# A change to a kernel

A Trainium2 kernel in raw Bass. Each change is traced through the code before it is run; then its result is given, and at the end why.

## The inputs

From the reference program:

~~~python
D_MODEL = 1024
BATCH = 1
SEQ = 256
DEPTH = 1
PLE_DIM = 256
HEAD_DIM = 64
FOX_HEADS = 8
RWKV_HEADS = 8
FOX_WIDTH = FOX_HEADS * HEAD_DIM
RWKV_WIDTH = RWKV_HEADS * HEAD_DIM
MIX_WIDTH = FOX_WIDTH + RWKV_WIDTH
Q_BLOCK = 128
DECAY_LORA = 64
ICLR_LORA = 64
GATE_LORA = 128
FOX_IN = 4 * FOX_WIDTH + FOX_HEADS
RWKV_IN = 3 * RWKV_WIDTH + DECAY_LORA + ICLR_LORA + GATE_LORA
IN_WIDTH = FOX_IN + RWKV_IN
FOX_SPLIT_IDX = (FOX_WIDTH, 2 * FOX_WIDTH, 3 * FOX_WIDTH, 4 * FOX_WIDTH)
RWKV_SPLIT_IDX = (RWKV_WIDTH, 2 * RWKV_WIDTH, 3 * RWKV_WIDTH,
                  3 * RWKV_WIDTH + DECAY_LORA, 3 * RWKV_WIDTH + DECAY_LORA + ICLR_LORA)
N_EXPERTS = 32
TOP_K = 4
EXPERT_FF = 1024
SWIGLU_LIMIT = 7.0
SWIGLU_ALPHA = 1.702
MOE_BLOCK = 256
NORM_EPS = 1e-6
GN_EPS = 64e-5
kernel_name = "fox_rwkv7_hybrid_moe_ple_block"
~~~

The reference program's inputs, by name, type and shape:

~~~text
x: float32 [1, 256, 1024]
p: float32 [1, 1, 256, 256]
mix_norm: float32 [1, 1024]
w_in: float32 [1, 1024, 3848]
fox_f_bias: float32 [1, 8]
fox_q_norm: float32 [1, 64]
fox_k_norm: float32 [1, 64]
rwkv_mu: float32 [1, 1792]
rwkv_w0: float32 [1, 512]
rwkv_w2: float32 [1, 64, 512]
rwkv_a0: float32 [1, 512]
rwkv_a2: float32 [1, 64, 512]
rwkv_g2: float32 [1, 128, 512]
rwkv_k_k: float32 [1, 512]
rwkv_k_a: float32 [1, 512]
rwkv_r_k: float32 [1, 8, 64]
rwkv_ln_w: float32 [1, 512]
rwkv_ln_b: float32 [1, 512]
w_out: float32 [1, 1024, 1024]
moe_norm: float32 [1, 1024]
w_router: float32 [1, 1024, 32]
b_router: float32 [1, 32]
w_gu: float32 [1, 32, 1024, 2048]
b_gu: float32 [1, 32, 2048]
w_down: float32 [1, 32, 1024, 1024]
b_down: float32 [1, 32, 1024]
ple_norm: float32 [1, 1024]
w_ple_gate: float32 [1, 1024, 1024]
w_ple_proj: float32 [1, 256, 1024]
final_norm: float32 [1024]
~~~

## The kernel

This version passes the check below. Parts that the changes do not touch are left out, as marked.

~~~python
from contextlib import ExitStack
import concourse.bass as bass
from concourse import mybir
F32 = mybir.dt.float32
F16 = mybir.dt.float16
I32 = mybir.dt.int32
ALU = mybir.AluOpType
ACT = mybir.ActivationFunctionType
AX = mybir.AxisListType
P = 128
D = 1024
SEQ = 256
TB = SEQ // P
KD = D // P
PLE = 256
HD = 64
NHEAD = 8
NJ = NHEAD * HD // P
CH = 64
NC = SEQ // CH
NE = 32
TOPK = 4
FF = 1024
KF = FF // P
LIMIT = 7.0
SALPHA = 1.702
EPS = 1e-6
GN_EPS = 64e-5
DECAY = 0.6065306597126334
SLOTS = 64
NCH = SEQ // SLOTS
NITEM = NE + SEQ * TOPK // SLOTS
IW = NITEM + 1
NSLOT = 6
PW = 512
FAR = 1000.0
PLACE = (8, 9, 0, 1, 2, 10, 3, 6, 11, 7, 4, 5, 12, 13, 14)
NEXTRA = 3
NHALF = 7
PAD = -3.0e38
FOXW, RW0 = NHEAD * HD, 4 * NHEAD * HD + NHEAD
ZP = [(RW0 + 3 * FOXW, 256), (RW0 + FOXW, PW), (RW0, PW), (RW0 + 2 * FOXW, PW),
      (0, PW), (FOXW, PW), (3 * FOXW, PW), (2 * FOXW, PW)]
Z_PIECE = [0] * 2 + [1] * 4 + [2] * 4 + [3] * 4 + [4] * 4 + [5] * 4 + [6] * 4
NZ = len(Z_PIECE)
N_SHIFT = 14
Z_DONE = [2, 6, 10, 14, 18, 22, 26, NZ + 3]
def layout(spec):
    at, out = 0, {}
    for name, n in spec:
        out[name] = (at, at + n)
        at += n
    return out, at
CONST, NCONST = layout([("blk", P), ("inclT", CH), ("strictT", CH), ("m0", CH)]
# ... lines 55 to 58 left out
PARAM, NPARAM = layout([("mix", KD), ("moe", KD), ("ple", KD), ("mu", N_SHIFT), ("w0", NJ), ("a0", NJ), ("k_k", NJ),
                        ("k_a", NJ), ("r_k", NJ), ("ln_w", NJ), ("ln_b", NJ), ("qn", 1), ("kn", 1), ("fb", 1), ("ident", P)])
NPAIR = NHEAD // 2
LEVELS = range(1, 6)
ASIDE = ("zh", "qsq", "ffa", "fc", "qn", "kn", "ffe", "qexp", "kexp", "fg", "mx", "p", "pr", "wo")
MIX_ORDER = [("z", 18), ("z", 19), ("ma", 0), ("z", 20), ("aa", 0), ("z", 21), ("z", 26), ("zh", 22),
# ... lines 65 to 75 left out
PE_STEPS = ([f"hT{k}" for k in range(KD)] + ["z0", "z1"] + [f"z{n}" for n in range(2, 7)] + ["uwua"]
# ... lines 77 to 80 left out
ON_VECTOR = {"ma": ["at"], "aa": ["aa", "mq1", "cen"], "qsq": ["qsq"], "ffa": ["ffabs"], "fc": ["fc"],
             "qn": ["qn", "ksqf"], "kn": ["kn"]}
ON_SCALAR = {"qss": ["qln"], "kss": ["kln"], "qexp": ["qrs"], "kexp": ["krs"],
# ... lines 84 to 107 left out
DVE_STEPS = (["init", "hn0", "hn1"] + [f"hT{k}" for k in range(0, KD, 2)]
# ... lines 109 to 112 left out
ACT_STEPS = (["ssq0", "rstd0", "ssq1", "rstd1"] + [f"hT{k}" for k in range(1, KD, 2)]
# ... lines 114 to 116 left out
def fox_rwkv7_moe_ple(nc, t, out):
    with ExitStack() as ctx:
        def sb(name, shape, dt=F32):
            return ctx.enter_context(nc.sbuf_tensor(name, shape, dt))
        def sem(name):
            return ctx.enter_context(nc.semaphore(name))
        PS = ctx.enter_context(nc.psum_tensor("PS", [P, 8, 512], F32))
        PSF = PS[:, :, :].rearrange("p b n -> p (b n)")
# ... lines 125 to 129 left out
        B = sb("B", [P, 15, D])
        FG = sb("FG", [P, NJ, SEQ])
        FV = sb("FV", [P, TB, FOXW])
        rz = sb("rz", [P, 4, SEQ + 4])
        LZ = sb("LZ", [P, 2, SEQ])
# ... lines 135 to 138 left out
        S = sb("S", [P, 2, NJ * HD])
        XU = sb("XU", [P, 2, NJ * HD])
        WC = sb("WC", [P, NJ * NC])
# ... lines 142 to 144 left out
        EI = sb("EI", [1, 64], I32)
        RI = sb("RI", [P, IW, TB])
        GI = sb("GI", [P, IW, TB])
        bT = FG[:, 0:2, :].rearrange("p a b -> p (a b)")
        def c_(name):
            return con[:, CONST[name][0]:CONST[name][1]]
        def p_(name, i=0):
            a = PARAM[name][0] + i
            return prm[:, a:a + 1]
        ident = prm[:, PARAM["ident"][0]:PARAM["ident"][1]]
        def flat(i):
            return B[:, PLACE[i], :]
        def b4(i):
            return flat(i).rearrange("p (j t) -> p j t", j=NJ)
        def b16(i):
            return flat(i).rearrange("p (g c) -> p g c", g=NJ * NC)
        def q_at(k):
            return 13 if k < 5 else 4
        def half(h2):
            return slice(64 * h2, 64 * h2 + 64)
        def summed(dst, b0):
            return ([(slice(0, P), dst[:, 0:512], PS[:, b0, :])]
                    + [(half(h2), dst[half(h2), 512:1024], PS[half(1 - h2), b0 + 1, :]) for h2 in range(2)])
        def level_half(i, k, bit):
            return b16(i).rearrange("p g (a s b) -> p g a s b", s=2, b=1 << k)[:, :, :, bit, :]
        def bank(b, w=512):
            return PS[:, b, 0:w]
        def banks16(b):
            return PSF[:, b * 512:b * 512 + 1024].rearrange("p (g c) -> p g c", g=16)
        def two(b):
            return PSF[:, b * 512:b * 512 + 1024]
        xs = xq[:, :].rearrange("p (b d) -> p b d", b=TB)
        QT = xq[:, 0:D].rearrange("p (j t) -> p j t", j=NJ)
        KT = xq[:, D:2 * D].rearrange("p (j t) -> p j t", j=NJ)
        scale_x = [B[:, PLACE[b], 0:P] for b in range(TB)]
        AR = B[:, PLACE[10]:PLACE[10] + 2, :].rearrange("p a n -> p (a n)").rearrange("p (g s c) -> p g s c", g=16, s=2)
# ... lines 181 to 184 left out
        PP = B[:, 12, :].rearrange("p (b n) -> p b n", b=TB)
# ... lines 186 to 191 left out
        wproj1 = B[:, 13, 0:PW], B[:, 13, PW:2 * PW]
        centre = XU[:, 0, 0:CH]
        pTt = XU[:, :, :].rearrange("p a n -> p (a n)").rearrange("p (k t) -> p k t", k=2)
        ht2 = hT[:, :, :].rearrange("p a b -> p (a b)")
        dead = CONST["blk"][0]
# ... lines 197 to 200 left out
        NEARLY, KEPT_ITEM = len(early), 17
        e_g, e_s, e_l, e_act = (ht2[:, 512 * a:512 * a + 512] for a in range(4))
        fv2 = FV[:, :, :].rearrange("p a b -> p (a b)")
        tmp8 = fv2[0:8, 0:768].rearrange("p (s t) -> p s t", s=3)
        ff4 = fv2[:, 768:1024]
        def z_bank(n):
            return 3 if n == NZ else 2 if n == NZ + 2 else n % 4
        xT, aT = fv2[:, 0:512], fv2[:, 512:1024]
        PM = rzf[:, 0:TB * SLOTS].rearrange("p (b t) -> p b t", b=TB)
        PG = rzf[:, 128:128 + 2 * TB * SLOTS].rearrange("p (b t) -> p b t", b=TB)
        GTs = rzf[:, 512:768]
        LT = [rzf[:, 512 + b * P:512 + (b + 1) * P] for b in range(TB)]
        OHB = rzf[:, 768:768 + SLOTS]
        ysb = B[:, 14, 0:512]
        Xg = B[:, 14, 512:1024]
        LG = S[:, 1, 0:72].rearrange("p (b e) -> p b e", b=TB)
        LGR = S[:, 1, 72:144].rearrange("p (b e) -> p b e", b=TB)
        TOP = S[:, 1, 144:160].rearrange("p (b n) -> p b n", b=TB)
        CK = LZ[:, :, :].rearrange("p a b -> p (a b)")[:, 0:3 * P]
        SCORES = (0, 6, 0, 6)
        STATE_X, STATE_U, STATE_D, STATE_Y = (4 * 512 + SEQ * n for n in (0, 1, 0, 2))
        R = S[:, 0, :].rearrange("p (s e) -> p s e", e=NE)
        RR = aT.rearrange("p (s e) -> p s e", e=NE)
        RRT, GRT = lora[:, 0:SEQ], lora[:, SEQ:2 * SEQ]
        SEL4 = lora[:, 2 * SEQ:3 * SEQ].rearrange("p (b n) -> p b n", b=TB)
        OH = lora[:, 768:768 + IW]
        EF = lora[:, 848:848 + IW]
        s_x = [sem(f"x{b}_landed") for b in range(TB)]
        s_prm = sem("parameters_landed")
        s_in = sem("constants_landed")
        s_aux = sem("small_weights_landed")
        s_slot = [sem(f"slot{i}_landed") for i in range(NSLOT)]
        s_bd = sem("b_down_landed")
        s_x2 = sem("x_again_landed")
        s_bt = sem("expert_bias_landed")
        s_we = [sem(f"expert_piece{q}_landed") for q in range(6)]
        s_odd = [sem(f"odd_expert_piece{q}_landed") for q in range(3, 6)]
        s_early = sem("kept_item_first_rows_landed")
        s_kept = sem("kept_item_second_piece_landed")
        s_ple = sem("layer_projection_landed")
        s_ple1 = sem("layer_projection_second_half_landed")
        s_gate = [sem(f"gate_weights{q}_landed") for q in range(2)]
        s_gf = sem("final_gain_landed")
        s_pe = sem("tensor_steps_done")
        s_dve = sem("vector_steps_done")
        s_act = sem("scalar_steps_done")
# ... lines 247 to 270 left out
        def value(names):
            return {n: i + 1 for i, n in enumerate(names)}
        pe_at = value(PE_STEPS)
        dve_at, act_at = value(DVE_STEPS), value(ACT_STEPS)
        TPE_STEPS = ["s0", "s1", "pl1", "t00", "t01", "t10", "gate0", "t11", "gate1", "gate2", "gate3", "gate4"]
        TDVE_STEPS = ["x300", "x301", "hT00", "x310", "x311", "hT10", "half0", "half1",
                      "gp0", "x40", "gp1", "x41", "part0", "out00", "out01", "gp2", "x42", "gp3", "x43", "gain10", "sum1", "part1",
                      "gp4", "x44", "sq4", "out11"]
        TACT_STEPS = ["hT01", "sq00", "sq01", "ln0", "rstd0", "hT11", "sq10", "sq11", "ln1", "rstd1", "gate0", "sq0",
# ... lines 280 to 284 left out
        def finish(ins, who, name):
            names, s = tables[who]
            assert names[done[who]] == name, (who, names[done[who]], name)
            done[who] += 1
            ins.then_inc(s, 1)
        block = ctx.enter_context(nc.Block())
        @block.sync
        def _(sp):
# ... lines 293 to 295 left out
            def piece(n, src, cols):
                sp.dma_start(ring[:, n % NSLOT, 0:KD * cols], src).then_inc(s_slot[n % NSLOT], 16)
# ... lines 298 to 307 left out
            def first_item(q):
                sp.dma_start(ring[:, q, :], t["we"][0, q]).then_inc(s_we[q], 16)
            def after(n):
                sp.wait_ge(s_pe, pe_at[f"z{n}"])
# ... lines 312 to 328 left out
            sp.dma_start(xq[:, :], t["x"]).then_inc(s_x2, 16)
            sp.wait_ge(s_pe, pe_at[f"y{NC - 1}"])
            for a in range(2):
                sp.dma_start(extra[a], t["we"][1, 3 + a]).then_inc(s_odd[a], 16)
            sp.wait_ge(s_dve, dve_at[f"o{NPAIR - 1}"])
            sp.dma_start(bT, t["bT"]).then_inc(s_bt, 16)
            def rows_early(u, n=1):
                dst = early[u] if n == 1 else B[:, 13, :]
                sp.dma_start(dst, t["we"][KEPT_ITEM, 0, :, u * PW:(u + n) * PW]).then_inc(s_early, 16)
# ... lines 338 to 352 left out
            def place(q, odd):
                return extra[q - 3] if odd and q >= 3 else ring[:, q, :]
            def landed(q, odd):
                return s_odd[q - 3] if odd and q >= 3 else s_we[q]
            half = KD * PW // 2
            def front(n, dst, src):
                sp.wait_ge(s_half, n + 1)
                sp.dma_start(dst[:, 0:half], src[:, 0:half]).then_inc(s_front[n], 16)
            for q in range(6):
                dst, src = place(q, q < 3), t["we"][1 if q < 3 else 2, q]
                front(q, dst, src)
                sp.wait_ge(s_used, q + 1)
                sp.dma_start(dst[:, half:], src[:, half:]).then_inc(landed(q, q < 3), 16)
            sp.wait_ge(s_dve, dve_at["tabs"])
            pairs = sp.value_load(EI[0:1, NITEM + 2:NITEM + 3], min_val=NE // 2 - 2, max_val=NITEM // 2 - 2)
            last_pair = pairs + 1
            EARLY = 4
            def weights(i, a=0):
                return sp.value_load(EI[0:1, bass.ds(i + a, 1)], min_val=0, max_val=NE - 1)
            def load(e, q, odd):
                sp.dma_start(place(q, odd), t["we"][bass.ds(e, 1), q, :, :].rearrange("a p n -> (a p) n"))\
                    .then_inc(landed(q, odd), 16)
            def ahead(i, odd, halved=False):
                e, e_next = weights(i), weights(i, 1)
                for q in range(6):
                    if halved and q == 0:
                        front(6, ring[:, 0, :], t["we"][2, 0])
                        sp.wait_ge(s_used, 7)
                        sp.dma_start(ring[:, 0, half:], t["we"][2, 0, :, half:]).then_inc(s_we[0], 16)
                        continue
                    sp.wait_ge(s_used, 6 * i + (q - 5))
                    load(e if q < 3 else e_next, q, odd == (q < 3))
            def in_turn(i, odd, qs=range(6), kept_item=False):
                e = weights(i)
                for q in qs:
                    if kept_item and q == 1:
                        continue
                    sp.wait_ge(s_used, 6 * i + (q - 5 if q < 3 else q - 11))
                    if kept_item and q == 0:
                        sp.dma_start(ring[:, 0, NEARLY * PW:], t["we"][KEPT_ITEM, 0, :, NEARLY * PW:]).then_inc(s_we[0], 16)
                    else:
                        load(e, q, odd)
# ... lines 395 to 417 left out
            def store(b, q):
                sp.dma_start(out[:, b, q * PW:(q + 1) * PW], xs[:, b, q * PW:(q + 1) * PW]).then_inc(s_out, 16)
# ... lines 420 to 429 left out
        def _(pe):
            def fin(mm, name):
                finish(mm, "pe", name)
# ... lines 433 to 447 left out
            def z(n, halves=(0, 1)):
# ... lines 449 to 458 left out
                first = n >= NZ or n == 0 or Z_PIECE[n - 1] != piece
                if first and n != NZ:
                    pe.wait_ge(s_slot[piece % NSLOT], 16 * (piece // NSLOT + 1))
                if n == NZ:
                    pe.wait_ge(s_aux, 64)
                width = ZP[piece][1]
                w = ring[:, piece % NSLOT, 0:KD * width].rearrange("p (k c) -> p k c", k=KD)
                at = (n - Z_PIECE.index(piece)) * P if n < NZ else 0
                for k in range(4 * halves[0], 4 * halves[-1] + 4):
                    flags = dict(start=(k == 0), stop=(k == KD - 1))
                    if n == 0 and k % 2:
                        pe.wait_ge(s_act, act_at[f"hT{k}"])
                    elif n == 0:
                        pe.wait_ge(s_dve, dve_at[f"hT{k}"])
                    if n < NZ:
                        mm = pe.matmul(bank(z_bank(n), SEQ), w[:, k, at:at + P], hT[:, k, :], **flags)
                    elif n == NZ:
                        rows = slice(NE * (k % 4), NE * (k % 4) + NE)
                        four = wff[:, k // 4 * 4:k // 4 * 4 + 4, :].rearrange("p k n -> p (k n)")
                        mm = pe.matmul(PS[rows, z_bank(n), 0:SEQ], four, hT[:, k, :], start=(k < 4), stop=(k >= 4))
                    else:
                        b = n - NZ - 1
# ... lines 481 to 483 left out
            def sums(b0, src, name):
                for j in range(NJ // 2):
                    for turned in range(2):
                        for h2 in range(2):
                            i, o = half(h2), half(h2 ^ turned)
                            mm = pe.matmul(PS[o, b0 + turned, j * SEQ:(j + 1) * SEQ], blk[i, i], src[i, j + 2 * turned, :],
                                           start=True, stop=True)
                fin(mm, name)
# ... lines 492 to 509 left out
            pe.wait_ge(s_in, 16)
            sums(6, b4(7), "ssk")
            def per_head(*products, n=CH):
                for g in range(16):
                    for b0, lhs, rhs, turned in products:
                        for h2 in range(2):
                            f = PSF[half(h2 ^ turned), b0 * 512 + g * n:b0 * 512 + (g + 1) * n]
                            mm = pe.matmul(f, lhs(half(h2), g), rhs(half(h2), g), start=True, stop=True)
                return mm
            def eye(rows, g):
                return prm[rows, PARAM["ident"][0] + rows.start:PARAM["ident"][0] + rows.stop]
            def centred(rows, g):
                return centre[rows, :]
            def blocks(i):
                return lambda rows, g: b16(i)[rows, g, :]
# ... lines 525 to 527 left out
            pe.wait_ge(s_act, act_at["nk"])
            sums(6, b4(7), "bn")
            def columns(i, k, bit):
                return lambda rows, g: level_half(i, k, bit)[rows, g]
            def ar(s):
                return lambda rows, g: AR[rows, g, s, :]
            def masked(rows, g):
                return lora[rows, g * CH:(g + 1) * CH]
            def matrices(kind):
                if kind == "ma":
# ... lines 538 to 540 left out
                elif kind == "aa":
                    pe.wait_ge(s_dve, dve_at["at"])
                    fin(per_head((4, ar(0), blocks(4), 1), (6, blocks(4), ar(0), 0)), "aa0")
                elif kind == "ff":
# ... lines 545 to 554 left out
            def level(kind, k):
# ... lines 556 to 574 left out
                    elif k == 5:
                        pe.wait_ge(s_act, act_at[f"z{NZ - 1}"])
                        beside = ((0, blocks(1), ar(1), 0),)
                    fin(per_head((6, masked, blocks(8), 1), *beside), f"q{k}")
                elif kind == "t":
                    pe.wait_ge(s_act, act_at[f"q{k}"])
                    fin(per_head((6, blocks(14), columns(q_at(k), k, 0), 1), (7, blocks(q_at(k)), columns(14, k, 1), 0), n=CH // 2), f"t{k}")
                else:
                    pe.wait_ge(s_act, act_at[f"q{k}"])
                    fin(per_head((7, blocks(q_at(k)), columns(14, k, 1), 0), n=CH // 2), f"tt{k}")
            def heads(kind, j):
                both = [(2 * j + h2, slice(64 * h2, 64 * h2 + 64)) for h2 in range(2)]
                if kind == "sc":
                    b0 = SCORES[j]
                    if j == 0:
                        pe.wait_ge(s_dve, dve_at["fc"])
                        pe.wait_ge(s_dve, dve_at["kn"])
                        pe.wait_ge(s_dve, dve_at["mki"])
                    elif j == 1:
                        pe.wait_ge(s_act, act_at["q5"])
                        pe.wait_ge(s_dve, dve_at["tt5"])
                    for h2, (h, rows) in enumerate(both):
                        r = slice(rows.start, rows.start + 8)
                        a = CONST["delta"][0] + h
                        pe.matmul(PS[:, b0 + h2, 0:3 * P], con[r, a:a + 1].to_broadcast([8, P]), CK[r, :],
                                  start=True, stop=False, skip_group_check=True)
                    for b in range(TB):
                        for h2, (h, rows) in enumerate(both):
                            n = (b + 1) * P
                            mm = pe.matmul(PS[:, b0 + h2, b * P:b * P + n], QT[rows, j, b * P:(b + 1) * P], KT[rows, j, 0:n],
                                           start=False, stop=True, skip_group_check=True)
                elif kind == "pt":
                    pe.wait_ge(s_dve, dve_at[f"pr{j}"])
                    if j == 0:
                        pe.wait_ge(s_act, act_at[f"z{NZ + 1}"])
                        pe.wait_ge(s_act, act_at[f"z{NZ + 2}"])
                    else:
                        pe.wait_ge(s_dve, dve_at[f"o{j - 1}"])
                    for h2 in range(2):
                        for i in range(3):
                            a = 3 * h2 + i
                            mm = pe.transpose(PSF[:, 1024 + a * P:1024 + (a + 1) * P], att[j % 2][:, h2, i * P:(i + 1) * P], ident)
                else:
                    pe.wait_ge(s_act, act_at[f"pt{j}"])
                    for b, i in ((0, 0), (1, 1), (1, 2)):
                        for h2, (h, rows) in enumerate(both):
                            a = (3 * h2 + i) * P
                            mm = pe.matmul(PS[rows, 3, SEQ + b * P:SEQ + (b + 1) * P], FV[:, max(0, i - 1), h * HD:(h + 1) * HD],
                                           attT[:, a:a + P], start=(i < 2), stop=(i != 1))
                fin(mm, f"{kind}{j}")
            def state(kind, c):
                def both(at, pairs):
                    for j in range(NJ):
                        g = j * NC + c
                        for i, (lhs, rhs) in enumerate(pairs):
                            for h2 in range(2):
                                rows = half(h2)
                                mm = pe.matmul(PSF[rows, at + j * 64:at + (j + 1) * 64], lhs(rows, g, j), rhs(rows, g, j),
                                               start=(i == 0), stop=(i == len(pairs) - 1))
                    return mm
                def blk_(i):
                    return lambda rows, g, j: b16(i)[rows, g, :]
                def of(x, s):
                    return lambda rows, g, j: x[rows, s, j * 64:(j + 1) * 64]
                def ar_(s):
                    return lambda rows, g, j: AR[rows, g, s, :]
                if kind == "x":
                    if c == 0:
                        pe.wait_ge(s_dve, dve_at[f"tt{max(LEVELS)}"])
                        pe.wait_ge(s_act, act_at["bp"])
                    else:
                        pe.wait_ge(s_dve, dve_at[f"s{c - 1}"])
                    mm = both(STATE_X, [(ar_(0), of(S, c % 2))] * (c > 0) + [(blk_(2), blk_(3))])
                elif kind == "u":
                    pe.wait_ge(s_act, act_at[f"x{c}"])
                    mm = both(STATE_U, [(blk_(14), of(XU, 0))])
                elif kind == "d":
                    pe.wait_ge(s_dve, dve_at[f"u{c}"])
                    mm = both(STATE_D, [(blk_(6), of(XU, 1)), (blk_(7), blk_(3))])
                else:
                    pe.wait_ge(s_dve, dve_at[f"u{c}"])
                    if c:
                        pe.wait_ge(s_act, act_at[f"y{c - 1}"])
                    mm = both(STATE_Y, [(of(S, c % 2), ar_(1))] * (c > 0) + [(of(XU, 1), blk_(12)), (blk_(3), blk_(13))])
                fin(mm, f"{kind}{c}")
            def w_out(b, q, ks):
                w = ring[:, 4 + q, :].rearrange("p (k c) -> p k c", k=KD)
                for k in ks:
                    mm = pe.matmul(bank(2 * q + b), mixT[:, k, b * P:(b + 1) * P], w[:, k, :],
                                   start=(k == 0), stop=(k == KD - 1))
                return mm
            for kind, n in MIX_ORDER:
                if kind == "zh":
                    z(n, halves=(0,))
                elif kind == "wo":
                    if n == 0:
                        pe.wait_ge(s_slot[4], 32)
                        pe.wait_ge(s_dve, dve_at[f"o{NPAIR - 3}"])
                        w_out(0, 0, range(NJ - 2))
                    elif n == 1:
                        pe.wait_ge(s_dve, dve_at[f"o{NPAIR - 2}"])
                        w_out(0, 0, range(NJ - 2, NJ - 1))
                    else:
                        pe.wait_ge(s_slot[5], 32)
                        w_out(0, 1, range(NJ - 1))
# ... lines 680 to 685 left out
                elif kind in ("x", "u", "d", "y"):
                    state(kind, n)
                elif kind not in ASIDE:
                    matrices(kind)
            fox, rwkv = range(NJ), range(NJ, KD)
# ... lines 691 to 693 left out
            pe.wait_ge(s_dve, dve_at["vsq"])
            sums(6, b4(1), "var")
            w_out(1, 0, fox)
            w_out(1, 1, fox)
            def x_transposes(b, q):
                pe.wait_ge(s_dve, dve_at[f"xo{b}{q}"])
                for k in range(4):
                    a = (4 * q + k) * P
                    mm = pe.transpose(PS[:, 4 + 2 * b + q, k * P:(k + 1) * P], xs[:, b, a:a + P], ident)
                fin(mm, f"T{b}{q}")
            def logits(b, ks):
                for k in ks:
                    rows = slice(NE * (k % 4), NE * (k % 4) + NE)
                    mm = pe.matmul(PS[rows, b, 0:P], wr[:, k, :], h2T[:, k, b * P:(b + 1) * P], start=(k < 4), stop=(k >= 4))
                return mm
            def folded(b):
                pe.wait_ge(s_dve, dve_at[f"lt{b}"])
                fin(pe.matmul(PS[:, b, P:P + NE], LT[b], c_("fold"), start=True, stop=True), f"lg{b}")
# ... lines 712 to 730 left out
            def project(b, k):
                mm = pe.matmul(bank(2 + b), pTt[:, k, b * P:(b + 1) * P], wproj0[:, k, :], start=(k == 0), stop=(k == 1))
                if k == 1:
                    fin(mm, f"pp{2 * b}")
            def project_late(b, k):
                mm = pe.matmul(bank(6 + b), pTt[:, k, b * P:(b + 1) * P], wproj1[k], start=(k == 0), stop=(k == 1))
                if b == 1 and k == 1:
                    finish(mm, "tpe", "pl1")
            pe.wait_ge(s_dve, dve_at["sel0"])
# ... lines 740 to 746 left out
            def rows4(i):
                return RR[:, i:i + 4, :].rearrange("p a b -> p (a b)")
            def overflow_rows():
                pe.wait_ge(s_act, act_at["pp2"])
                pe.wait_ge(s_dve, dve_at["rr"])
                for b in range(TB):
                    mm = pe.transpose(PS[:, 2, b * P:(b + 1) * P], rows4(4 * b), ident)
                fin(mm, "rrT")
                for b in range(TB):
                    mm = pe.transpose(PS[:, 3, b * P:(b + 1) * P], rows4(8 + 4 * b), ident)
                fin(mm, "grT")
                for b in range(TB):
                    mm = pe.matmul(PS[:, 5, 0:1], SEL4[:, b, :], c_("ones")[:, 0:1], start=(b == 0), stop=(b == 1))
                fin(mm, "count")
            def overflow_places():
                pe.wait_ge(s_dve, dve_at["valid"])
                fin(pe.matmul(PS[:, 0, 0:1], c_("tri"), col[:, 20:21], start=True, stop=True), "pos")
            def overflow_tables():
                pe.wait_ge(s_dve, dve_at["oh"])
                pe.wait_ge(s_act, act_at["grT"])
                for b in range(TB):
                    mm = pe.matmul(PS[:, 4, b * 64:b * 64 + IW], RRT[:, b * P:(b + 1) * P], OH, start=True, stop=True)
                fin(mm, "ri")
                for b in range(TB):
                    mm = pe.matmul(PS[:, 2, b * 64:b * 64 + IW], GRT[:, b * P:(b + 1) * P], OH, start=True, stop=True)
                fin(mm, "gi")
                pe.matmul(PS[:, 1, 0:IW], c_("eval"), OH, start=True, stop=True)
                fin(pe.matmul(PS[0:1, 1, NITEM + 1:NITEM + 2], col[:, 21:22], c_("ones")[:, 0:1], start=True, stop=True), "ei")
            def start_sums():
                pe.wait_ge(s_bd, 16)
                for b in range(TB):
                    for q in range(2):
                        rows = slice(NE * (2 * q + b), NE * (2 * q + b) + NE)
                        pe.matmul(bank(2 * q + b), GRT[rows, b * P:(b + 1) * P], bdn[rows, :],
                                  start=True, stop=True)
            def gather(n):
                pe.wait_ge(s_sel, n)
                for b in range(TB):
                    for h in range(2):
                        mm = pe.matmul(PS[64 * h:64 * h + 64, 6, :], PM[:, b, :], xs[:, b, 512 * h:512 * h + 512],
                                       start=(b == 0), stop=(b == TB - 1))
                mm.then_inc(s_gath, 1)
            def turn(n):
                pe.wait_ge(s_xg, n)
                for c in range(4):
                    mm = pe.transpose(PS[:, 6, c * P:(c + 1) * P], Xg[:, c * P:(c + 1) * P], ident)
                mm.then_inc(s_xtp, 1)
            def scatter():
                for b in range(TB):
                    for q in range(2):
                        rows = slice(64 * q, 64 * q + 64)
                        mm = pe.matmul(bank(2 * q + b), GTs[rows, b * P:(b + 1) * P], ysb[rows, :],
                                       start=False, stop=False, skip_group_check=True)
                mm.then_inc(s_scat, 1)
            def scatter_last():
                for b in range(TB):
                    for q in range(2):
                        rows = slice(64 * q, 64 * q + 64)
                        mm = pe.matmul(bank(2 * q + b), GTs[rows, b * P:(b + 1) * P], ysb[rows, :],
                                       start=False, stop=False, skip_group_check=True)
                    finish(mm, "tpe", f"s{b}")
            def product(i, odd, q, bank_, lhs, first, kept_item=False, behind=False, halved=False, front=None):
                weights = extra[q - 3] if odd and q >= 3 else ring[:, q, :]
                if kept_item and q == 1:
# ... lines 811 to 836 left out
            def half_of(T):
                return lambda k: T[:, k % 4 * P + k // 4 * SLOTS:k % 4 * P + k // 4 * SLOTS + SLOTS]
# ... lines 839 to 847 left out
                def former():
                    pe.wait_ge(s_ysb, i)
                    pe.wait_ge(s_gt, i)
                    scatter()
                def gate_matrix():
                    pe.wait_ge(s_glu, i + 1)
                    for b in range(TB):
                        mm = pe.transpose(PS[:, 5, b * P:(b + 1) * P], PG[:, b, :], ident)
                    mm.then_inc(s_gtp, 1)
                def halves(q):
                    if not isinstance(i, int):
                        return {}
                    n = q if i == 1 and q < 3 else q if i == 2 and q >= 3 else 6 if i == 2 and q == 0 else None
                    return dict(halved=i == 0 or i == 1 and q == 0, front=n)
# ... lines 862 to 916 left out
            def last_transposes(b, q):
                pe.wait_ge(s_tdve, tdve_at[f"x3{b}{q}"])
                for k in range(4):
                    a = (4 * q + k) * P
                    mm = pe.transpose(PS[:, 4 + q, k * P:(k + 1) * P], xs[:, b, a:a + P], ident)
                finish(mm, "tpe", f"t{b}{q}")
            def gates(b, q, ks, c0=0, c1=PW):
                w = wgate[:, q, :].rearrange("p (k c) -> p k c", k=KD)
                for k in ks:
                    mm = pe.matmul(PS[:, 2 * q + b if c0 == 0 else 4, 0:c1 - c0], hT[:, k, b * P:(b + 1) * P], w[:, k, c0:c1],
                                   start=(k == 0), stop=(k == KD - 1))
                return mm
# ... lines 929 to 945 left out
        def _(act):
            chain = [0]
            def link(ins):
                chain[0] += 1
                ins.then_inc(s_al, 1)
                act.wait_ge(s_al, chain[0])
            def fin(ins, name):
                finish(ins, "act", name)
            def pe_done(name):
                act.wait_ge(s_pe, pe_at[name])
            eps = epsc[:, 0:1]
            act.wait_ge(s_dve, dve_at["init"])
            def inverse_root(dst, ss, bias):
                link(act.activation(dst, ss, ACT.Ln, bias=bias, scale=1.0 / D))
                return act.activation(dst, dst, ACT.Exp, scale=-0.5)
# ... lines 961 to 969 left out
            for k in range(1, KD, 2):
                pe_done(f"hT{k}")
                fin(act.activation(hT[:, k, :], bank(k, SEQ), ACT.Copy, scale=p_("mix", k)), f"hT{k}")
            def z(n):
                pe_done(f"z{n}")
                if n < N_SHIFT:
                    if n >= 4:
                        act.wait_ge(s_dve, dve_at[f"sh{n - 4}"])
                    fin(act.activation(rz[:, n % 4, 1:SEQ + 1], bank(n % 4, SEQ), ACT.Copy), f"z{n}")
                elif n < 18:
                    fin(act.activation(QT[:, n - 14, :], bank(n % 4, SEQ), ACT.Copy), f"z{n}")
                elif n < 22:
                    fin(act.activation(KT[:, n - 18, :], bank(n % 4, SEQ), ACT.Copy), f"z{n}")
                elif n < NZ:
                    fin(act.activation(FG[:, n - 22, :], bank(n % 4, SEQ), ACT.Copy), f"z{n}")
                elif n == NZ:
                    fin(act.activation(ff4, bank(z_bank(n), SEQ), ACT.Copy), f"z{n}")
                else:
                    act.wait_ge(s_dve, dve_at["fc"])
                    fin(act.activation(FV[:, n - NZ - 1, :], bank(z_bank(n)), ACT.Copy, scale=0.5), f"z{n}")
            for n in range(6):
                z(n)
# ... lines 992 to 996 left out
            for j in range(NJ):
                cols = slice((j % 2) * SEQ, (j % 2 + 1) * SEQ)
                act.activation(b4(3)[:, j, :], PS[:, 4 + j // 2, cols], ACT.Sigmoid, bias=p_("w0", j))
                ins = act.activation(b4(4)[:, j, :], PS[:, 6 + j // 2, cols], ACT.Sigmoid, bias=p_("a0", j))
            fin(ins, "swaa")
            for n in range(7, 10):
# ... lines 1003 to 1010 left out
            pe_done("g")
            fin(act.activation(flat(5), two(4), ACT.Copy), "g")
            for n in range(10, 18):
                z(n)
            def rsqrt(dst, src, eps_col):
                for rows, d, sums_at in summed(dst, src):
                    ins = act.activation(d, sums_at, ACT.Ln, bias=eps_col[rows, :], scale=1.0 / HD)
                link(ins)
                return act.activation(dst, dst, ACT.Exp, scale=-0.5)
            for kind, n in MIX_ORDER:
# ... lines 1021 to 1044 left out
                elif kind == "q":
                    pe_done(f"q{n}")
                    fin(act.activation(flat(q_at(n)), two(6), ACT.Copy), f"q{n}")
                    if n == 1:
                        fin(act.activation(flat(7), two(4), ACT.Copy), "kp")
                    elif n == 2:
                        fin(act.activation(flat(3), two(2), ACT.Copy), "vp")
                    elif n == 4:
                        fin(act.activation(flat(6), two(4), ACT.Copy), "bp")
                elif kind == "p":
                    act.wait_ge(s_dve, dve_at[f"mx{n}"])
                    b0, m = SCORES[n], 16 * (n % 2)
                    for h2 in range(2):
                        act.activation(att[n % 2][:, h2, 0:P], PS[:, b0 + h2, 0:P], ACT.Exp,
                                       bias=col[:, m + h2:m + h2 + 1], accum_out=col[:, m + 4 + h2:m + 5 + h2])
                        ins = act.activation(att[n % 2][:, h2, P:3 * P], PS[:, b0 + h2, P:3 * P], ACT.Exp,
                                             bias=col[:, m + 2 + h2:m + 3 + h2], accum_out=col[:, m + 6 + h2:m + 7 + h2])
                    fin(ins, f"p{n}")
                elif kind == "pt":
                    pe_done(f"pt{n}")
                    if n:
                        pe_done(f"o{n - 1}")
                    fin(act.activation(attT, PSF[:, 1024:1024 + 6 * P], ACT.Copy), f"pt{n}")
                elif kind == "x":
                    pe_done(f"x{n}")
                    fin(act.activation(XU[:, 0, :], PSF[:, STATE_X:STATE_X + SEQ], ACT.Copy), f"x{n}")
                elif kind == "y":
                    pe_done(f"y{n}")
                    fin(act.activation(b4(8)[:, :, n * CH:(n + 1) * CH],
                                       PSF[:, STATE_Y:STATE_Y + SEQ].rearrange("p (j t) -> p j t", j=NJ), ACT.Copy), f"y{n}")
            act.preload_act_table_set("natural_log_exp_and_others")
            pe_done("var")
            fin(rsqrt(flat(1), 6, epsc[:, 1:2]), "gsd")
            def squares_x(b, q):
                act.wait_ge(s_dve, dve_at[f"xo{b}{q}"])
                spare = (ysb, Xg, xT, rzf[:, 0:512])[2 * b + q]
                fin(act.activation(spare, xs[:, b, 512 * q:512 * q + 512],
                                   ACT.Square, accum_out=col[:, 2 * b + q:2 * b + q + 1]), f"sq{b}{q}")
            def turned(b, q):
                pe_done(f"T{b}{q}")
                fin(act.activation(h2T[:, 4 * q:4 * q + 4, b * P:(b + 1) * P],
                                   bank(4 + 2 * b + q).rearrange("p (k t) -> p k t", k=4), ACT.Copy), f"T{b}{q}")
            def rms(b):
                act.wait_ge(s_dve, dve_at[f"half{b}"])
                act.wait_ge(s_act, act_at[f"sq{b}1"])
                fin(inverse_root(col[:, 4 + b:5 + b], col[:, 2 * b + 1:2 * b + 2], col[:, 6 + b:7 + b]), f"rx{b}")
            squares_x(0, 0)
            squares_x(0, 1)
            rms(0)
            squares_x(1, 0)
            turned(1, 0)
            squares_x(1, 1)
            turned(1, 1)
            rms(1)
            act.wait_ge(s_dve, dve_at["top"])
# ... lines 1100 to 1102 left out
            def projected(b):
                pe_done(f"pp{2 * b}")
                fin(act.activation(PP[:, b, 0:PW], bank(2 + b), ACT.Copy), f"pp{2 * b}")
            def gathered(n):
                act.wait_ge(s_gath, n)
                act.activation(Xg, bank(6), ACT.Copy).then_inc(s_xg, 1)
            projected(0)
            act.wait_ge(s_act, act_at["pp0"])
# ... lines 1111 to 1113 left out
            pe_done("grT")
            fin(act.activation(GRT, PS[:, 3, 0:SEQ], ACT.Copy), "grT")
            def item(i, last=False):
                act.wait_ge(s_glu, i + 1)
                act.activation(e_s, e_g, ACT.Sigmoid, scale=SALPHA).then_inc(s_sig, 1)
                act.wait_ge(s_atp, i + 1)
                act.activation(aT, bank(7), ACT.Copy).then_inc(s_aT, 1)
                if not last:
                    gathered(i + 2)
                act.wait_ge(s_used, 6 * i + 6)
                act.activation(ysb, bank(4), ACT.Copy).then_inc(s_ysb, 1)
            item(0)
            act.wait_ge(s_dve, dve_at["tabs"])
# ... lines 1127 to 1130 left out
            def fin_t(ins, name):
                finish(ins, "tact", name)
            def square(name, n, src, at):
                fin_t(act.activation(junk[:, at:at + src.shape[-1]], src, ACT.Square, accum_out=col[:, n:n + 1]), name)
            def transposed(b):
                act.wait_ge(s_tpe, tpe_at[f"t{b}1"])
                for k in range(4, KD):
                    ins = act.activation(hT[:, k, b * P:(b + 1) * P], PS[:, 5, (k - 4) * P:(k - 3) * P], ACT.Copy,
                                         scale=p_("ple", k))
                fin_t(ins, f"hT{b}1")
                for q in range(2):
                    act.wait_ge(s_tdve, tdve_at[f"x3{b}{q}"])
                    square(f"sq{b}{q}", 2 * b + q, xs[:, b, q * PW:(q + 1) * PW], PW * (2 * b + q))
            def root(name, dst, ss, bias):
                fin_t(act.activation(dst, ss, ACT.Ln, bias=bias, scale=1.0 / D), f"ln{name}")
                act.wait_ge(s_tact, tact_at[f"ln{name}"])
                fin_t(act.activation(dst, dst, ACT.Exp, scale=-0.5), f"rstd{name}")
            def gated(g, b, c0, c1, bank_, at):
                act.wait_ge(s_tpe, tpe_at[f"gate{g}"])
                fin_t(act.activation(gate[:, b * D + c0:b * D + c1], PS[:, bank_, at:at + c1 - c0],
                                     ACT.Sigmoid, scale=col[:, 4 + b:5 + b]), f"gate{g}")
            def squared(g, b, c0, c1):
                act.wait_ge(s_tdve, tdve_at[f"x4{g}"])
                square(f"sq{g}", 20 + g, xs[:, b, c0:c1], 4 * PW + (PW * g if g < 3 else 3 * PW))
# ... lines 1155 to 1183 left out
            act.wait_ge(s_tdve, tdve_at["gain10"])
            fin_t(act.activation(xs[:, 1, 0:PW], xs[:, 1, 0:PW], ACT.Copy, scale=col[:, 15:16]), "out10")
        @block.vector
        def _(v):
            chain = [0]
            def link(ins):
                chain[0] += 1
                ins.then_inc(s_vl, 1)
                v.wait_ge(s_vl, chain[0])
            def fin(ins, name):
                finish(ins, "dve", name)
                v.wait_ge(s_dve, dve_at[name])
            def pe_done(name):
                v.wait_ge(s_pe, pe_at[name])
            def act_done(name):
                v.wait_ge(s_act, act_at[name])
            def tt(o, a, b, op):
                return v.tensor_tensor(o, a, b, op)
            def bc(name, g=16):
                return c_(name).unsqueeze(1).to_broadcast([P, g, CH])
            v.memset(epsc[:, 0:1], EPS)
            v.memset(epsc[:, 1:2], GN_EPS)
# ... lines 1206 to 1215 left out
            def shift(n):
                dst = LZ[:, n, :] if n < 2 else b4((1, 0, 2)[(n - 2) // 4])[:, (n - 2) % 4, :]
                act_done(f"z{n}")
                link(tt(dst, rz[:, n % 4, 0:SEQ], rz[:, n % 4, 1:SEQ + 1], ALU.subtract))
                fin(v.scalar_tensor_tensor(out=dst, in0=dst, scalar=p_("mu", n), in1=rz[:, n % 4, 1:SEQ + 1],
                                           op0=ALU.mult, op1=ALU.add), f"sh{n}")
# ... lines 1222 to 1265 left out
            def blocks4():
                return PSF[:, 2048:4096].rearrange("p (g s c) -> p g s c", g=16, s=2)
            def normalise(off, name, scale, step):
                link(tt(xq[:, off:off + D], xq[:, off:off + D], rzf, ALU.mult))
                fin(v.tensor_scalar(xq[:, off:off + D], xq[:, off:off + D], p_(name), scale, ALU.mult, ALU.mult), step)
            def mask_level(k):
                if k > 1:
                    pe_done(f"q{k - 1}")
                fin(tt(lora[:, :].rearrange("p (g c) -> p g c", g=16), b16(9), bc(f"m{k}T"), ALU.mult), f"mq{k}")
            def update(i, k, bit, b):
                part = level_half(i, k, bit)
                return tt(part, bank(b).rearrange("p (g a b) -> p g a b", g=16, b=1 << k), part, ALU.add)
# ... lines 1278 to 1369 left out
            def add_mix(b, q):
                pe_done(f"xo{b}{q}")
                dst = xs[:, b, q * 512:(q + 1) * 512]
                fin(tt(dst, bank(2 * q + b), dst, ALU.add), f"xo{b}{q}")
            def turned(b, q):
                pe_done(f"T{b}{q}")
                fin(v.tensor_copy(h2T[:, 4 * q:4 * q + 4, b * P:(b + 1) * P],
                                  bank(4 + 2 * b + q).rearrange("p (k t) -> p k t", k=4)), f"T{b}{q}")
            def half_mean(b):
                act_done(f"sq{b}0")
                fin(v.tensor_scalar(col[:, 6 + b:7 + b], col[:, 2 * b:2 * b + 1], 1.0 / D, EPS, ALU.mult, ALU.add), f"half{b}")
            SEL, EX, RT = R[:, 2:4, :], R[:, 4:6, :], R[:, 6:8, :]
            def choose(b):
                act_done(f"rx{b}")
                pe_done(f"lg{b}")
                link(v.scalar_tensor_tensor(out=LG[:, b, 0:NE], in0=PS[:, b, P:P + NE], scalar=col[:, 4 + b:5 + b], in1=brt[:, :],
                                            op0=ALU.mult, op1=ALU.add))
                link(v.max(TOP[:, b, :], LG[:, b, 0:NE]))
                link(v.memset(TOP[:, b, TOPK:8], PAD))
                link(v.match_replace(LGR[:, b, :], TOP[:, b, :], LG[:, b, :], PAD))
                fin(tt(SEL[:, b, :], LGR[:, b, 0:NE], LG[:, b, 0:NE], ALU.not_equal), f"sel{b}")
# ... lines 1391 to 1398 left out
            def partial_logits(b):
                pe_done(f"lt{b}")
                fin(v.tensor_copy(LT[b], bank(b, P)), f"lt{b}")
# ... lines 1402 to 1405 left out
            def tab(T, i, b):
                return T[:, i, b:b + 1] if isinstance(i, int) else T[:, bass.ds(i, 1), b]
            def select(i):
                for b in range(TB):
                    ins = v.tensor_scalar(PM[:, b, :], c_("iota_s")[:, 0:SLOTS], tab(RI, i, b), col[:, 4 + b:5 + b],
                                          ALU.is_equal, ALU.mult)
                ins.then_inc(s_sel, 1)
            def one_hot(i):
                e = float(i) if isinstance(i, int) else EF[:, bass.ds(i, 1)]
                v.tensor_scalar(OHB, c_("eval")[:, 0:SLOTS], e, None, ALU.is_equal).then_inc(s_ohb, 1)
            def gathered_turned(n):
                a = PARAM["moe"][0]
                v.wait_ge(s_xtp, n)
                tt(xT.rearrange("p (c h s) -> p c h s", c=4, h=2), bank(6).rearrange("p (c h s) -> p c h s", c=4, h=2),
                   prm[:, a:a + KD].rearrange("p (h c) -> p c h", h=2).unsqueeze(3).to_broadcast([P, 4, 2, SLOTS]),
                   ALU.mult).then_inc(s_xT, 1)
# ... lines 1422 to 1449 left out
            def overflow_places():
                pe_done("rrT")
                fin(v.tensor_copy(RRT, PS[:, 2, 0:SEQ]), "rrT")
                pe_done("count")
                fin(v.tensor_scalar(col[:, 20:21], PS[:, 5, 0:1], c_("thr"), None, ALU.is_gt), "valid")
            def overflow_one_hot():
                pe_done("pos")
                link(v.tensor_copy(col[:, 21:22], PS[:, 0, 0:1]))
                link(v.tensor_scalar(OH, c_("iota_i"), col[:, 21:22], col[:, 20:21], ALU.is_equal, ALU.mult))
                fin(v.tensor_reduce(col[:, 21:22], OH[:, 0:IW - 1].rearrange("p (n two) -> p n two", two=2)[:, :, 0],
                                    AX.X, ALU.add), "oh")
            def overflow_tables():
                pe_done("ei")
                v.tensor_copy(RI[:, NE:IW, :], PS[:, 4, 0:128].rearrange("p (b i) -> p i b", b=TB)[:, NE:IW, :])
                v.tensor_copy(GI[:, NE:IW, :], PS[:, 2, 0:128].rearrange("p (b i) -> p i b", b=TB)[:, NE:IW, :])
                v.tensor_copy(EF, PS[:, 1, 0:IW])
                v.tensor_copy(EI[0:1, 0:NITEM + 1], PS[0:1, 1, 0:NITEM + 1])
                v.tensor_scalar(EI[0:1, NITEM + 1:NITEM + 2], PS[0:1, 1, NITEM + 1:NITEM + 2], 2.0, -1.0, ALU.mult, ALU.add)
                fin(v.tensor_scalar(EI[0:1, NITEM + 2:NITEM + 3], PS[0:1, 1, NITEM + 1:NITEM + 2], -2.0, None, ALU.add),
                    "tabs")
# ... lines 1470 to 1506 left out
            def fin_t(ins, name):
                finish(ins, "tdve", name)
                v.wait_ge(s_tdve, tdve_at[name])
            def add_experts(b, q):
                v.wait_ge(s_tpe, tpe_at[f"s{b}"])
                dst = xs[:, b, q * PW:(q + 1) * PW]
                fin_t(tt(dst, bank(2 * q + b), dst, ALU.add), f"x3{b}{q}")
            def last_turned(b):
                v.wait_ge(s_tpe, tpe_at[f"t{b}0"])
                a = PARAM["ple"][0]
                fin_t(tt(hT[:, 0:4, b * P:(b + 1) * P], bank(4).rearrange("p (k t) -> p k t", k=4),
                         prm[:, a:a + 4].unsqueeze(2).to_broadcast([P, 4, P]), ALU.mult), f"hT{b}0")
# ... lines 1519 to 1527 left out
            def gated(g, b, c0, c1):
                sig = gate[:, b * D + c0:b * D + c1]
                p = PP[:, b, c0:c1] if c0 < PW else PS[:, 6 + b, c0 - PW:c1 - PW]
                v.wait_ge(s_tact, tact_at[f"gate{g}"])
                v.wait_ge(s_tpe, tpe_at["pl1"])
                fin_t(tt(sig, p, sig, ALU.mult), f"gp{g}")
                fin_t(tt(xs[:, b, c0:c1], xs[:, b, c0:c1], sig, ALU.add), f"x4{g}")
            def apply_gain(b, q, name):
                dst = xs[:, b, q * PW:(q + 1) * PW]
                fin_t(tt(dst, dst, gfin[:, q * PW:(q + 1) * PW], ALU.mult), name)
            def scaled(b, q, name):
                dst = xs[:, b, q * PW:(q + 1) * PW]
                fin_t(v.scalar_tensor_tensor(out=dst, in0=dst, scalar=col[:, 14 + b:15 + b], in1=gfin[:, q * PW:(q + 1) * PW],
                                             op0=ALU.mult, op1=ALU.mult), name)
# ... lines 1542 to 1564 left out
    def put(name, a):
        con[:, CONST[name][0]:CONST[name][1]] = a
# ... lines 1567 to 1590 left out
def kernel(**inputs):
# ... lines 1592 to 1595 left out
    def chunks(w):
        n = w.shape[-1]
        return np.ascontiguousarray(w.reshape(-1, P, n).transpose(1, 0, 2).reshape(P, -1))
    def cols(w):
        return w.reshape(-1, P).T
    def rep(w):
        return np.ascontiguousarray(np.broadcast_to(w.reshape(1, -1), (P, w.size)))
    mu = a["rwkv_mu"][0]
    R_, K_, V_, L_ = mu[0:512], mu[512:1024], mu[1024:1536], mu[1536:1792]
    prm = np.zeros((P, NPARAM), np.float32)
    for name, w in [("mix", cols(a["mix_norm"][0])), ("moe", cols(a["moe_norm"][0])), ("ple", cols(a["ple_norm"][0])),
# ... lines 1607 to 1610 left out
                    ("qn", np.tile(a["fox_q_norm"][0], 2)[:, None]), ("kn", np.tile(a["fox_k_norm"][0], 2)[:, None])]:
# ... lines 1612 to 1632 left out
    for name, w in host.items():
        w = np.ascontiguousarray(w)
        arrays[f"in_{name}"] = w
        t[name] = nc.dram_tensor(f"in_{name}", w.shape, mybir.dt.from_np(w.dtype), kind="ExternalInput").ap()
    out = nc.dram_tensor("out_0", (SEQ, D), F32, kind="ExternalOutput").ap()
# ... lines 1638 to 1641 left out
~~~

## The check

Each version is built for the chip and then run in the instruction-level simulator with its race detector on. The run must end, and the outputs must be finite and agree with the reference within bounds. A version can fail by a data race, a semaphore race, a deadlock, NaN or inf, wrong values, a read of memory that it has not written, or a refusal by the build. The simulator fills memory that was never written with NaN and refuses most reads of bytes that still belong to an earlier tile. The race detector takes semaphore waits and drains, with what follows from them, as order. Queue order serves between TensorE's matmuls and transposes, except in the row-tile case below; on another engine it does not order a compute instruction's write after an earlier compute instruction's read, whatever the distance. It also counts as data races, when nothing orders them, two engines on one PSUM bank and 32-partition quadrant, reads included; two matmuls from different row tiles of one tiling mode into one bank and quadrant; and two Pool instructions in which different Q7 cores both read or both write the same 16 partitions, the cores being counted from each operand's start partition. A wait on an engine's compute instruction covers its earlier compute instructions. Most reads of SBUF or PSUM bytes last written under another tensor's name are refused, padding included.

## Change 1, to the kernel above

~~~diff
--- before.py
+++ after.py
@@ -623,6 +623,17 @@
                                            attT[:, a:a + P], start=(i < 2), stop=(i != 1))
                 fin(mm, f"{kind}{j}")
             def state(kind, c):
+                def four(at, pairs):
+                    for j in range(NJ // 2):
+                        for i, (lhs, rhs) in enumerate(pairs):
+                            for turned in range(2):
+                                for h2 in range(2):
+                                    rows, a = half(h2), j + 2 * turned
+                                    mm = pe.matmul(PSF[half(h2 ^ turned), at + a * 64:at + (a + 1) * 64],
+                                                   lhs(rows, a * NC + c, a), rhs(rows, a * NC + c, a),
+                                                   start=(i == 0 and j == 0 and not turned), stop=(i == len(pairs) - 1),
+                                                   skip_group_check=True)
+                    return mm
                 def both(at, pairs):
                     for j in range(NJ):
                         g = j * NC + c
@@ -655,7 +666,7 @@
                     pe.wait_ge(s_dve, dve_at[f"u{c}"])
                     if c:
                         pe.wait_ge(s_act, act_at[f"y{c - 1}"])
-                    mm = both(STATE_Y, [(of(S, c % 2), ar_(1))] * (c > 0) + [(of(XU, 1), blk_(12)), (blk_(3), blk_(13))])
+                    mm = four(STATE_Y, [(of(S, c % 2), ar_(1))] * (c > 0) + [(of(XU, 1), blk_(12)), (blk_(3), blk_(13))])
                 fin(mm, f"{kind}{c}")
             def w_out(b, q, ks):
                 w = ring[:, 4 + q, :].rearrange("p (k c) -> p k c", k=KD)
@@ -1070,8 +1081,12 @@
                     fin(act.activation(XU[:, 0, :], PSF[:, STATE_X:STATE_X + SEQ], ACT.Copy), f"x{n}")
                 elif kind == "y":
                     pe_done(f"y{n}")
-                    fin(act.activation(b4(8)[:, :, n * CH:(n + 1) * CH],
-                                       PSF[:, STATE_Y:STATE_Y + SEQ].rearrange("p (j t) -> p j t", j=NJ), ACT.Copy), f"y{n}")
+                    y_at = PSF[:, STATE_Y:STATE_Y + SEQ].rearrange("p (j t) -> p j t", j=NJ)
+                    y_to = b4(8)[:, :, n * CH:(n + 1) * CH]
+                    act.activation(y_to[:, 0:2, :], y_at[:, 0:2, :], ACT.Copy)
+                    for h2 in range(2):
+                        ins = act.activation(y_to[half(h2), 2:4, :], y_at[half(1 - h2), 2:4, :], ACT.Copy)
+                    fin(ins, f"y{n}")
             act.preload_act_table_set("natural_log_exp_and_others")
             pe_done("var")
             fin(rsqrt(flat(1), 6, epsc[:, 1:2]), "gsd")
~~~

### Trace

1. The diff, hunk by hunk.
- Hunk 1 adds `four(at, pairs)` on TensorE. It loops j in 0..1, then pairs, `turned`, `h2`, with `a = j + 2 * turned`. It reads operands on `half(h2)` and writes `PSF[half(h2 ^ turned), at + a*64 : at + (a+1)*64]`. `start` is true only for i == 0, j == 0, turned == 0, and `skip_group_check=True` is set.
- Hunk 2 makes step `y{c}` call `four(STATE_Y, ...)` instead of `both`. Pairs, waits and `fin` are unchanged.
- Hunk 3 splits the ScalarE `y{n}` copy into three activations: blocks 0:2 straight, blocks 2:4 with the partition halves swapped. `fin` moves to the last one.

2. Addresses. `STATE_X, STATE_U, STATE_D, STATE_Y = (4 * 512 + SEQ * n for n in (0, 1, 0, 2))` gives STATE_Y = 2048 + 512 = 2560, which is bank 5, columns 0..255. X, U and D lie in bank 4. NJ = 4, so a = 0..3 takes columns 0..63, 64..127, 128..191 and 192..255 of bank 5. The turned and unturned outputs therefore share one bank.

3. The old `both` in bank 5. With h2 = 0, operands on partitions 0..63 write PSUM partitions 0..63. With h2 = 1, operands on 64..127 write partitions 64..127. The Trainium skill, "TensorE: Matmul & The Clock Gate", states that the row tile follows the operands' SBUF start partition and the column tile follows the output's start partition. So row tile 0 wrote only quadrants 0 and 1, and row tile 64 wrote only quadrants 2 and 3. No quadrant of bank 5 saw two row tiles.

4. `four` by hand, c = 0. The pairs are `(of(XU, 1), blk_(12))` and `(blk_(3), blk_(13))`. Every matmul has K = 64, M = 64, N = 64, so all run in one 64×64 tiling mode. For j = 0, i = 0:
- m1: turned 0, h2 0, a 0. Row tile 0, partitions 0..63, columns 0..63, start True.
- m2: turned 0, h2 1, a 0. Row tile 64, partitions 64..127, columns 0..63, start True.
- m3: turned 1, h2 0, a 2. Row tile 0, partitions 64..127, columns 128..191, start False.
- m4: turned 1, h2 1, a 2. Row tile 64, partitions 0..63, columns 128..191, start False.
Then i = 1 repeats these four with start False and stop True. j = 1 does the same with a = 1 and 3. That is 16 matmuls for c = 0 and 24 for each of c = 1..3, where three pairs are used.

5. Do two row tiles write one bank and quadrant with nothing between them? m2 (row tile 64) and m3 (row tile 0) both write bank 5, quadrants 2 and 3, back to back. m1 (row tile 0) and m4 (row tile 64) both write quadrants 0 and 1. `four` contains no `wait_ge`, no drain and no `then_inc`; the only increment is `fin(mm, f"{kind}{c}")` after the last matmul. The check says queue order serves between TensorE instructions except across row tiles, and it counts two such matmuls into one bank and quadrant as a data race. The Trainium skill, "PSUM — Partial Sum Buffer", states that different row tiles cannot access one bank at the same time, that software must synchronise them, and that a different address in the same bank and quadrant still collides. Disjoint columns (0..63 against 128..191) therefore do not help. The race arises at m3 of `y0`, on every schedule, and recurs in each later chunk.

6. How the printed code keeps turned writes apart. `sums` writes `PS[o, b0 + turned, ...]`, so the turned half goes to the next bank. In `per_head` the "t" step uses `(6, ..., 1), (7, ..., 0)`, a separate bank for each `turned` value. `four` has no bank offset for `turned`; it moves only the columns, which is the condition met in step 5.

7. Are the written-bits right, apart from the race? The same PSUM page states that a start matmul clears the bits of the whole bank on the quadrants it writes, and that a matmul without start overwrites where the bit is clear and adds where it is set. m1 clears quadrants 0 and 1, and m2 clears quadrants 2 and 3. m3 and m4 find clear bits at columns 128..191 and overwrite. The i = 1 matmuls find set bits and add. For j = 1, columns 64..127 and 192..255 are still clear, so the first pair overwrites and later pairs add. For c = 1 and c = 3, m1 and m2 clear the bank again before three pairs accumulate. In issue order the sums come out as before. Whether the builder accepts first writes without start under `skip_group_check` is not printed; `scatter` uses that flag with start False, and the verdict does not rest on it.

8. Operand indices. `both` passed `g = j * NC + c` and `j`; `four` passes `a * NC + c` and `a`. For a = 3, c = 3, g = 15, the last of 16 blocks in `b16` and `AR`. `of(S, ...)` reads columns 192..255 of 256. Every a in 0..3 is covered once per pair and half, and the inputs are the same SBUF bytes as before.

9. The ScalarE copy. `y_at` is [128, 4, 64]. Blocks 0:2 (a = 0, 1) were written unturned and are copied straight. For a = 2, 3 the result of input half h2 lies at `half(h2 ^ 1)`, and the copy reads `y_at[half(1 - h2), 2:4, :]` into `y_to[half(h2), 2:4, :]`, which restores it. Both sides have 64 partitions starting at 0 or 64; PSUM source and SBUF destination are legal for ScalarE. The Trainium skill does not say whether input and output may start on different partitions; `rsqrt` through `summed` prints such an activation, so this is a small residual risk.

10. Waits around the copy. `pe_done(f"y{n}")` precedes all three reads. The three writes go to disjoint parts of `b4(8)`. `fin(ins, f"y{n}")` sits on the third activation, and the check says a wait on an instruction covers that engine's earlier ones. So `pe.wait_ge(s_act, act_at[f"y{c - 1}"])` still orders the next chunk's bank 5 writes after all three reads. The step counts on `s_pe` and `s_act` are unchanged, one increment per step. MIX_ORDER and the VectorE readers of `b4(8)` are left out.

11. Weighing. Values, indices, semaphore counts and the ScalarE ordering hold. The fault in step 5 is certain on every schedule and is met at the third matmul of `y0`, before any output could be compared. A build refusal is possible but nothing printed shows one. The forecast is a data race between row tiles 0 and 64 in PSUM bank 5.

Verdict before the run: it fails with a data race (chance of passing: 6 in 100).

### Result

The version failed with a data race.

~~~text
PsumBankConflict: PSUM bank conflict (core 0): PE WRITE(PS) and the earlier PE WRITE(PS) both use PSUM bank 5, partitions 64-95, and nothing orders them: the earlier instruction is PE instruction #1089 and engine PE is only synchronized with PE instructions through #1057. PSUM collision: two Tensor Engine matmuls from different row tiles (stationary operands at SBUF partitions 64 and 0, tiling mode 64x64) write the same PSUM bank quadrant (partitions 64-127 and 64-127) without ordering. The PE array runs different row tiles of one tiling mode concurrently; on trn2 this is NRT error 1004 (PSUM_COLLISION) at 4 or more fp32 columns per matmul and silently wrong sums at 1-2 columns.
Prior Instruction I-2070 :  PE Matmult out=[dt.float32@PS_set+264704:[[4096, 64], [1, 64]]] in=[dt.float32@B_set+995328:[[15360, 64], [1, 64]], dt.float32@XU_set+33024:[[512, 64], [1, 64]]] start_tensor_calc=True stop_tensor_calc=False tile_size=(64, 64) tile_position=(64, 64) 
Current Instruction I-2071 :  PE Matmult out=[dt.float32@PS_set+264832:[[4096, 64], [1, 64]]] in=[dt.float32@B_set+12800:[[15360, 64], [1, 64]], dt.float32@XU_set+384:[[512, 64], [1, 64]]] start_tensor_calc=False stop_tensor_calc=False tile_size=(64, 64) tile_position=(0, 64) 
~~~

## Why change 1 failed

Another version passed the same check. Against the failing version:

~~~diff
--- before.py
+++ after.py
@@ -219,6 +219,8 @@
         CK = LZ[:, :, :].rearrange("p a b -> p (a b)")[:, 0:3 * P]
         SCORES = (0, 6, 0, 6)
         STATE_X, STATE_U, STATE_D, STATE_Y = (4 * 512 + SEQ * n for n in (0, 1, 0, 2))
+        def y_turned(c):
+            return SCORES[c] * 512 + 3 * P
         R = S[:, 0, :].rearrange("p (s e) -> p s e", e=NE)
         RR = aT.rearrange("p (s e) -> p s e", e=NE)
         RRT, GRT = lora[:, 0:SEQ], lora[:, SEQ:2 * SEQ]
@@ -593,6 +595,8 @@
                     elif j == 1:
                         pe.wait_ge(s_act, act_at["q5"])
                         pe.wait_ge(s_dve, dve_at["tt5"])
+                    else:
+                        pe.wait_ge(s_act, act_at[f"y{j - 2}"])
                     for h2, (h, rows) in enumerate(both):
                         r = slice(rows.start, rows.start + 8)
                         a = CONST["delta"][0] + h
@@ -623,16 +627,15 @@
                                            attT[:, a:a + P], start=(i < 2), stop=(i != 1))
                 fin(mm, f"{kind}{j}")
             def state(kind, c):
-                def four(at, pairs):
+                def four(at, at_turned, pairs):
                     for j in range(NJ // 2):
                         for i, (lhs, rhs) in enumerate(pairs):
                             for turned in range(2):
                                 for h2 in range(2):
                                     rows, a = half(h2), j + 2 * turned
-                                    mm = pe.matmul(PSF[half(h2 ^ turned), at + a * 64:at + (a + 1) * 64],
-                                                   lhs(rows, a * NC + c, a), rhs(rows, a * NC + c, a),
-                                                   start=(i == 0 and j == 0 and not turned), stop=(i == len(pairs) - 1),
-                                                   skip_group_check=True)
+                                    f = (at_turned if turned else at) + j * 64
+                                    mm = pe.matmul(PSF[half(h2 ^ turned), f:f + 64], lhs(rows, a * NC + c, a),
+                                                   rhs(rows, a * NC + c, a), start=(i == 0), stop=(i == len(pairs) - 1))
                     return mm
                 def both(at, pairs):
                     for j in range(NJ):
@@ -666,7 +669,8 @@
                     pe.wait_ge(s_dve, dve_at[f"u{c}"])
                     if c:
                         pe.wait_ge(s_act, act_at[f"y{c - 1}"])
-                    mm = four(STATE_Y, [(of(S, c % 2), ar_(1))] * (c > 0) + [(of(XU, 1), blk_(12)), (blk_(3), blk_(13))])
+                    pe.wait_ge(s_act, act_at[f"p{c}"])
+                    mm = four(STATE_Y, y_turned(c), [(of(S, c % 2), ar_(1))] * (c > 0) + [(of(XU, 1), blk_(12)), (blk_(3), blk_(13))])
                 fin(mm, f"{kind}{c}")
             def w_out(b, q, ks):
                 w = ring[:, 4 + q, :].rearrange("p (k c) -> p k c", k=KD)
@@ -1081,11 +1085,11 @@
                     fin(act.activation(XU[:, 0, :], PSF[:, STATE_X:STATE_X + SEQ], ACT.Copy), f"x{n}")
                 elif kind == "y":
                     pe_done(f"y{n}")
-                    y_at = PSF[:, STATE_Y:STATE_Y + SEQ].rearrange("p (j t) -> p j t", j=NJ)
                     y_to = b4(8)[:, :, n * CH:(n + 1) * CH]
-                    act.activation(y_to[:, 0:2, :], y_at[:, 0:2, :], ACT.Copy)
+                    act.activation(y_to[:, 0:2, :], PSF[:, STATE_Y:STATE_Y + P].rearrange("p (j t) -> p j t", j=2), ACT.Copy)
                     for h2 in range(2):
-                        ins = act.activation(y_to[half(h2), 2:4, :], y_at[half(1 - h2), 2:4, :], ACT.Copy)
+                        ins = act.activation(y_to[half(h2), 2:4, :],
+                                             PSF[half(1 - h2), y_turned(n):y_turned(n) + P].rearrange("p (j t) -> p j t", j=2), ACT.Copy)
                     fin(ins, f"y{n}")
             act.preload_act_table_set("natural_log_exp_and_others")
             pe_done("var")
~~~

`four` writes `PSF[half(h2 ^ turned), at + a * 64:...]` with `at` = `STATE_Y` = 2560, so turned and unturned outputs share bank 5. In `y0`, I-2070 (turned 0, h2 1, row tile 64) writes offset 264704 = 64 × 4096 + 2560. I-2071 (turned 1, h2 0, row tile 0) follows at 264832, 128 columns further, on the same partitions 64-127, with no wait or drain between.

The rule, from the message and the Trainium skill, "PSUM — Partial Sum Buffer", which agree: row tiles of one tiling mode must not write one bank and quadrant unordered. `both` was protected by writing the half that it reads, and `sums` by `b0 + turned`.

The repair `f = (at_turned if turned else at) + j * 64` sends turned outputs to `y_turned(c)`, columns 384..511 of bank 0 or 6, and the ScalarE copy reads them there. Within `four` each quadrant of each bank then sees one row tile, which cures the collision. The waits on `p{c}` and `y{j - 2}` order that bank against the scores.

A chip would be harmed: that page measures error 1004 from 4 fp32 columns per matmul, and these have 64. Its vendor quotation forbids two row tiles in one bank without naming quadrants, which both passing versions do in bank 5; on a chip that is not run.

The trace in hindsight. Step 5 decided it: its m2 and m3 are I-2070 at tile position (64, 64) and I-2071 at (0, 64), in `y0`. The result settles step 7's doubt: the build accepted first writes without start under `skip_group_check`. Step 7's sums are not run, since the race stopped this version and the passing version uses `start=(i == 0)`. Step 9's partition-swapped copy was built here and passes the simulator in the passing version; on a chip it is not run. Step 10 named MIX_ORDER and the VectorE readers of `b4(8)` as left out, and the verdict did not rest on them. The trace named no second fault.

To carry over. When a change makes 64×64 matmuls write the partition half opposite their operands, list row tile, bank and quadrant for each matmul in the unwaited run. Two row tiles of one tiling mode on one bank and quadrant, with no wait or drain between, collide even at disjoint columns.
